# A change to a kernel

A Trainium2 kernel in Tile for eight cores. Each change is traced through the code before it is run; then its result is given, and at the end why.

## The reference

~~~python
import math
import jax, jax.numpy as jnp
from jax import lax
import numpy as np
D_MODEL = 1024
BATCH = 1
SEQ = 256
DEPTH = 2
RET_HEADS = 4
RET_QK_DIM = D_MODEL // RET_HEADS
RET_V_DIM = 2 * RET_QK_DIM
RET_QK_TOTAL = RET_HEADS * RET_QK_DIM
RET_V_TOTAL = RET_HEADS * RET_V_DIM
RET_IN_COLS = 2 * RET_QK_TOTAL + 2 * RET_V_TOTAL
RET_CHUNK = 128
ROPE_BASE = 10000.0
CONV_WIDTH = 3
D_FF = 7 * D_MODEL // 2
N_EXPERTS = 8
TOP_K = 2
NORM_EPS = 1e-6
kernel_name = "hybrid_retention_shortconv_moe"
def _rmsnorm(x, g):
    xf = x.astype(jnp.float32)
    y = xf * lax.rsqrt(jnp.mean(xf * xf, axis=-1, keepdims=True) + NORM_EPS)
    return (y * g.astype(jnp.float32)).astype(x.dtype)
def _rotary(t, pos):
    d = t.shape[-1]
    inv_freq = ROPE_BASE ** (-jnp.arange(0, d, 2, dtype=jnp.float32) / d)
    ang = pos[:, None] * inv_freq[None, :]
    cos = jnp.cos(ang)[None, :, None, :]
    sin = jnp.sin(ang)[None, :, None, :]
    t1, t2 = t[..., : d // 2], t[..., d // 2:]
    return jnp.concatenate([t1 * cos - t2 * sin, t1 * sin + t2 * cos], axis=-1)
def _retention(xn, w_in, w_out):
    b, s, _ = xn.shape
    proj = (xn @ w_in).astype(jnp.float32)
    q = proj[..., :RET_QK_TOTAL].reshape(b, s, RET_HEADS, RET_QK_DIM)
    k = proj[..., RET_QK_TOTAL:2 * RET_QK_TOTAL].reshape(b, s, RET_HEADS, RET_QK_DIM)
    v = proj[..., 2 * RET_QK_TOTAL:2 * RET_QK_TOTAL + RET_V_TOTAL].reshape(b, s, RET_HEADS, RET_V_DIM)
    g = proj[..., 2 * RET_QK_TOTAL + RET_V_TOTAL:]
    pos = jnp.arange(s, dtype=jnp.float32)
    q = _rotary(q, pos)
    k = _rotary(k, pos) * (RET_QK_DIM ** -0.5)
    nc = s // RET_CHUNK
    def to_chunks(t):
        return t.reshape(b, nc, RET_CHUNK, RET_HEADS, t.shape[-1]).transpose(1, 0, 3, 2, 4)
    qc, kc, vc = to_chunks(q), to_chunks(k), to_chunks(v)
    log_gamma = jnp.log(1.0 - 2.0 ** (-5.0 - jnp.arange(RET_HEADS, dtype=jnp.float32)))
    idx = jnp.arange(RET_CHUNK, dtype=jnp.float32)
    diff = idx[:, None] - idx[None, :]
    causal = diff >= 0
    intra_decay = jnp.where(causal[None], jnp.exp(jnp.where(causal, diff, 0.0)[None] * log_gamma[:, None, None]), 0.0)
    q_decay = jnp.exp((idx[None, :] + 1.0) * log_gamma[:, None])
    k_decay = jnp.exp((RET_CHUNK - 1.0 - idx[None, :]) * log_gamma[:, None])
    chunk_decay = jnp.exp(RET_CHUNK * log_gamma)
    def step(state, inp):
        q_i, k_i, v_i = inp
        scores = jnp.einsum('bhid,bhjd->bhij', q_i, k_i) * intra_decay[None]
        inner = jnp.einsum('bhij,bhje->bhie', scores, v_i)
        cross = jnp.einsum('bhid,bhde->bhie', q_i * q_decay[None, :, :, None], state)
        new_state = state * chunk_decay[None, :, None, None] + jnp.einsum(
            'bhjd,bhje->bhde', k_i * k_decay[None, :, :, None], v_i)
        return new_state, inner + cross
    state0 = jnp.zeros((b, RET_HEADS, RET_QK_DIM, RET_V_DIM), jnp.float32)
    _, o = lax.scan(step, state0, (qc, kc, vc))
    o = o.transpose(1, 0, 3, 2, 4).reshape(b, s, RET_HEADS, RET_V_DIM)
    o = o * lax.rsqrt(jnp.mean(o * o, axis=-1, keepdims=True) + NORM_EPS)
    o = jax.nn.silu(g) * o.reshape(b, s, RET_V_TOTAL)
    return o.astype(xn.dtype) @ w_out
def _short_conv(xn, w_in, w_conv, w_out):
    s = xn.shape[1]
    proj = xn @ w_in
    gate_b = proj[..., :D_MODEL]
    gate_c = proj[..., D_MODEL:2 * D_MODEL]
    h = proj[..., 2 * D_MODEL:]
    u = (gate_c * h).astype(jnp.float32)
    u_pad = jnp.pad(u, ((0, 0), (CONV_WIDTH - 1, 0), (0, 0)))
    wc = w_conv.astype(jnp.float32)
    y = sum(wc[j][None, None, :] * u_pad[:, j:j + s, :] for j in range(CONV_WIDTH))
    y = gate_b.astype(jnp.float32) * y
    return y.astype(xn.dtype) @ w_out
def _swiglu(xn, w_gate, w_up, w_down):
    return (jax.nn.silu(xn @ w_gate) * (xn @ w_up)) @ w_down
def _moe_swiglu(xn, w_router, w_gate_e, w_up_e, w_down_e):
    b, s, d = xn.shape
    t = xn.reshape(b * s, d)
    logits = (t @ w_router).astype(jnp.float32)
    top_vals, top_idx = lax.top_k(logits, TOP_K)
    top_w = jax.nn.softmax(top_vals, axis=-1)
    gates = jnp.sum(jax.nn.one_hot(top_idx, N_EXPERTS, dtype=jnp.float32) * top_w[..., None], axis=1)
    out = jnp.zeros((b * s, d), jnp.float32)
    for e in range(N_EXPERTS):
        h = jax.nn.silu(t @ w_gate_e[e]) * (t @ w_up_e[e])
        out = out + gates[:, e:e + 1] * (h @ w_down_e[e]).astype(jnp.float32)
    return out.astype(xn.dtype).reshape(b, s, d)
def setup_float32(seed: int = 0) -> dict:
    key = jax.random.key(0)
    ks = jax.random.split(key, 24)
    def w(k, shape, fan_in):
        return jax.random.normal(k, shape, jnp.float32) * (fan_in ** -0.5)
    def gain(k):
        return 1.0 + 0.02 * jax.random.normal(k, (D_MODEL,), jnp.float32)
    return {
        "x": jax.random.normal(ks[0], (BATCH, SEQ, D_MODEL), jnp.float32),
        "norm_mix0": gain(ks[1]),
        "ret_w_in": w(ks[2], (D_MODEL, RET_IN_COLS), D_MODEL),
        "ret_w_out": w(ks[3], (RET_V_TOTAL, D_MODEL), RET_V_TOTAL),
        "norm_ffn0": gain(ks[4]),
        "ffn_w_gate": w(ks[5], (D_MODEL, D_FF), D_MODEL),
        "ffn_w_up": w(ks[6], (D_MODEL, D_FF), D_MODEL),
        "ffn_w_down": w(ks[7], (D_FF, D_MODEL), D_FF),
        "norm_mix1": gain(ks[8]),
        "conv_w_in": w(ks[9], (D_MODEL, 3 * D_MODEL), D_MODEL),
        "conv_w": w(ks[10], (CONV_WIDTH, D_MODEL), CONV_WIDTH),
        "conv_w_out": w(ks[11], (D_MODEL, D_MODEL), D_MODEL),
        "norm_ffn1": gain(ks[12]),
        "moe_router": w(ks[13], (D_MODEL, N_EXPERTS), D_MODEL),
        "moe_w_gate": w(ks[14], (N_EXPERTS, D_MODEL, D_FF), D_MODEL),
        "moe_w_up": w(ks[15], (N_EXPERTS, D_MODEL, D_FF), D_MODEL),
        "moe_w_down": w(ks[16], (N_EXPERTS, D_FF, D_MODEL), D_FF),
        "norm_final": gain(ks[17]),
    }
def reference_float32(x, norm_mix0, ret_w_in, ret_w_out, norm_ffn0, ffn_w_gate, ffn_w_up, ffn_w_down,
              norm_mix1, conv_w_in, conv_w, conv_w_out, norm_ffn1, moe_router, moe_w_gate,
              moe_w_up, moe_w_down, norm_final):
    mixer_params = [(norm_mix0, ret_w_in, ret_w_out), (norm_mix1, conv_w_in, conv_w, conv_w_out)]
    ffn_params = [(norm_ffn0, ffn_w_gate, ffn_w_up, ffn_w_down),
                  (norm_ffn1, moe_router, moe_w_gate, moe_w_up, moe_w_down)]
    h = x
    for i in range(DEPTH):
        mp = mixer_params[i]
        if i % 2 == 0:
            h = h + _retention(_rmsnorm(h, mp[0]), mp[1], mp[2])
        else:
            h = h + _short_conv(_rmsnorm(h, mp[0]), mp[1], mp[2], mp[3])
        fp = ffn_params[i]
        if i % 2 == 0:
            h = h + _swiglu(_rmsnorm(h, fp[0]), fp[1], fp[2], fp[3])
        else:
            h = h + _moe_swiglu(_rmsnorm(h, fp[0]), fp[1], fp[2], fp[3], fp[4])
    return _rmsnorm(h, norm_final)
_drawn_inputs = setup_float32
def setup_float32(seed=0):
    import zlib
    import numpy as np
    out = dict(_drawn_inputs(seed))
    spreads = {}
    factors = {}
    for name, (base, spread) in spreads.items():
        noise = np.random.default_rng([zlib.crc32(name.encode()), seed]).standard_normal(out[name].shape)
        drawn = base * np.exp(spread * noise) if base else spread * noise
        out[name] = __import__('jax').numpy.asarray(drawn.astype(out[name].dtype))
    for name, factor in factors.items():
        out[name] = (out[name] * factor).astype(out[name].dtype)
    return out
def setup_inputs():
    return {k: jnp.asarray(v).astype(jnp.bfloat16) for k, v in setup_float32(0).items()}
def reference(**inputs):
    out = reference_float32(**{k: v.astype(jnp.float32) for k, v in inputs.items()})
    return jax.tree.map(lambda v: v.astype(jnp.bfloat16), out)
~~~

## The kernel

This version passes the check below. Parts that the changes do not touch are left out, as marked.

~~~python
import numpy as np
import ml_dtypes
from concourse import mybir
import concourse.bass as bass
BF = mybir.dt.bfloat16
HF = mybir.dt.float16
F32 = mybir.dt.float32
I32 = mybir.dt.int32
U32 = mybir.dt.uint32
ALU = mybir.AluOpType
ACT = mybir.ActivationFunctionType
AX = mybir.AxisListType
CORES = ("core_a", "core_b", "hbm")
EPS = 1e-6
SYNC = mybir.DependencyInfo(mybir.DependencyClass.Sync, mybir.DependencyReason.DATA)
D = 1024
FF = 3584
def input_shard_spec():
    return {
        "ret_w_out": (CORES, None),
        "norm_ffn0": (CORES,),
        "ffn_w_gate": (None, CORES),
# ... lines 23 to 51 left out
def kernel(tc, ins, outs):
    nc = tc.nc
    tabs = [nc.inline_tensor(t, name=f"tab{i}") for i, t in enumerate(_tables())]
    with tc.sbuf_pool(name="persist", bufs=1) as P, tc.sbuf_pool(name="big", bufs=1) as BP:
        bufs = [
            P.tile([128, 2, 8, 128], HF, name="rX"),
            P.tile([128, 2, 8, 128], HF, name="gX"),
            P.tile([128, 8, 2, 128], BF, name="h3all"),
            P.tile([8, 256], BF, name="ssr"),
            P.tile([8, 256], F32, name="ss1"),
            P.tile([8, 256], F32, name="ss2"),
            P.tile([128, 8, 18], F32, name="lgr"),
# ... lines 64 to 67 left out
def _body(tc, ins, out, cc, P, BP, bufs, tabs):
    nc = tc.nc
    V, S, G, T, Y = nc.vector, nc.scalar, nc.gpsimd, nc.tensor, nc.sync
    x = ins["x"]
    sems = list(cc.sems)
    rX, gX, h3all, ssr, ss1, ss2, lgr = bufs
    rope_d, dec_d, hot_d, sel_d = tabs
    def quarters(t):
        v = t[:].rearrange("p a b c -> p (a b c)").bitcast(BF)
        return [v[:, q * 512:(q + 1) * 512].rearrange("p (r f) -> p r f", r=8) for q in range(4)]
    mr, fin = quarters(rX), quarters(gX)
    WGU = 16384
    E0 = 7 * WGU
    R4, R5, R6 = 4 * WGU, 5 * WGU, 6 * WGU
    place = {
        "wq": E0, "wro": E0 + 16384, "wfg": E0 + 20480, "wfd": E0 + 34816, "wci": E0 + 43008, "wco": E0 + 49152,
        "t1": R6, "t2": R6 + 2048, "xn": R4, "sg": R6 + 6144, "qk": R6 + 8192, "diag": R6 + 10240,
        "junk": R6 + 13312,
        "x_sb": R5, "xT": R5 + 4096, "v": R5 + 8192, "osq": R5 + 9216, "aT": R5 + 10240, "orb": R5 + 11264,
        "rope": R5 + 12288, "dec": R5 + 13312, "sT": R5 + 13824, "orow": R5 + 14592, "xo": R5 + 15104,
        "tg": E0 + 1024, "ts": E0 + 3072, "hh": E0 + 5120, "rg1": E0, "inv1": E0 + 7168, "rb1": E0 + 8192,
        "r2": E0 + 9216, "cg": E0 + 10240, "u": E0 + 11264, "yv": E0 + 12320, "yb": E0 + 13344, "yT": E0 + 14368,
        "h3s": E0 + 14880, "lgs": E0 + 15392,
        "xTo": E0 + 13344, "rg0": R6 + 4096, "inv0": R6 + 5120, "f1": R6 + 12288, "rtmp": E0 + 15488, "gfr": R4 + 4096, "hT": E0, "wd0": E0 + 16384, "wd1": E0 + 30720, "wd2": 0, "wd3": WGU, "hgf": E0 + 45056, "yt": E0 + 49152,
    }
    def sb(shape, dt, name, bufs=1, tag=None):
        if name in place:
            return BP.tile(shape, dt, name=name, offset=place[name], tag=name, bufs=bufs)
        return P.tile(shape, dt, name=name, tag=tag or name, bufs=bufs)
    def xch(dst, src, **kw):
        sem = sems.pop(0)
        inc = cc.remote_dma_broadcast_einops(dst, src, remote_sem=sem, **kw)
        cc.wait_inc(sem, inc, acquire=[dst])
    def a2a(dst, src):
        xch(dst, src, rearrange="R P S F -> S P R F")
    def ag(dst, src):
        xch(dst, src, repeat="R p f -> S p R f")
    def ag_rows(dst, src):
        xch(dst, src, repeat="R p f -> S (R p) f")
    queue = []
    def ld(dst, src, w=6):
        i = Y.dma_start(out=dst, in_=src)
        if len(queue) >= w:
            tc.add_manual_dep(i.ins, queue[-w].name, SYNC, reason="bounded prefetch queue")
        queue.append(i.ins)
    x_src = x[0].rearrange("(h p) d -> p h d", p=128)
    x_sb = sb([128, 2, 1024], BF, "x_sb")
# ... lines 115 to 117 left out
        Y.dma_start(out=x_sb[:, h, :], in_=x_src[:, h, :])
    S.dma_start(out=gl0[:], in_=ins["norm_mix0"].rearrange("(k p) -> k p", p=128))
    wro = sb([128, 2, 1024], BF, "wro")
    Y.dma_start(out=wro[:, 0, :], in_=ins["ret_w_out"][0:128, :])
    pid = Y.partition_id()
    hd = pid // 2
    wq = sb([128, 8, 1024], BF, "wq")
    win = ins["ret_w_in"].rearrange("(k p) c -> p k c", p=128)
    rope = sb([128, 2, 256], HF, "rope")
    dec = sb([128, 256], HF, "dec")
    sel = sb([8, 128], BF, "sel")
    xo = sb([128, 2, 128], BF, "xo")
    wfg = sb([128, 8, 896], BF, "wfg")
    wfd = sb([112, 4, 1024], BF, "wfd")
    wci = sb([128, 8, 384], BF, "wci")
    wco = sb([128, 1024], BF, "wco")
    rtr = sb([128, 8], BF, "rtr")
    hot = sb([128, 16], F32, "hot")
    gfr = sb([1, 1024], BF, "gfr")
    offs = [1024 + hd * 256, hd * 256, 2048 + pid * 256, 4096 + pid * 256]
    for j, o in enumerate(offs):
        for kh in range(2):
            Y.dma_start(out=wq[:, kh * 4:kh * 4 + 4, j * 256:(j + 1) * 256], in_=win[:, kh * 4:kh * 4 + 4, bass.ds(o, 256)])
        if j == 0:
            Y.dma_start(out=rope[:], in_=rope_d[:, :].rearrange("p (a b) -> p a b", a=2))
        if j == 1:
            Y.dma_start(out=dec[:], in_=dec_d[bass.ds(pid * 128, 128), :])
    Y.dma_start(out=wro[:, 1, :], in_=ins["ret_w_out"][128:256, :])
    Y.dma_start(out=sel[:], in_=sel_d[bass.ds(pid * 8, 8), :])
    Y.dma_start(out=xo[:], in_=x_src[:, :, bass.ds(pid * 128, 128)])
    gsrc = ins["ffn_w_gate"].rearrange("(k p) c -> p k c", p=128)
    usrc = ins["ffn_w_up"].rearrange("(k p) c -> p k c", p=128)
    for k in range(0, 8, 2):
        ld(wfg[:, k:k + 2, 0:448], gsrc[:, k:k + 2, :], 4)
# ... lines 152 to 164 left out
    def load_gu(c):
        t = BP.tile([128, 8, 2, 512], BF, name=f"wgu{c}", offset=c * WGU, tag=f"wgu{c}")
        wgu.append(t)
        for k in range(8):
            ld(t[:, k, 0, :], wgs[:, k, c * 512:(c + 1) * 512])
            ld(t[:, k, 1, :], wus[:, k, c * 512:(c + 1) * 512])
    for c in range(4):
        load_gu(c)
    ident = sb([128, 128], BF, "ident")
# ... lines 174 to 177 left out
    ones = sb([128, 128], BF, "ones")
# ... lines 179 to 182 left out
    zer = sb([128, 512], BF, "zer")
    V.memset(zer[:], 0.0)
    G.memset(identf[:], 0.0)
    G.affine_select(out=identf[:], in_=identf[:], compare_op=ALU.not_equal, fill=1.0, base=0, pattern=[[-1, 128]], channel_multiplier=1)
# ... lines 187 to 193 left out
    G.affine_select(out=upper[:], in_=upper[:], compare_op=ALU.is_ge, fill=1.0, base=0, pattern=[[-1, 128]], channel_multiplier=1)
    G.iota(iota[:], pattern=[[1, 256]], base=0, channel_multiplier=0, allow_small_or_imprecise_dtypes=True)
    G.tensor_scalar(ident8[:], identf[:], 0.125, None, op0=ALU.mult)
    G.dma_start(out=gl[0:8, :], in_=ins["norm_ffn1"].rearrange("(k p) -> k p", p=128))
    G.dma_start(out=gl[8:9, :], in_=ins["norm_ffn0"].rearrange("(o d) -> o d", o=1))
    G.dma_start(out=gl[9:10, :], in_=ins["norm_mix1"].rearrange("(o d) -> o d", o=1))
    G.dma_start(out=gl[10:13, :], in_=ins["conv_w"][:, :])
    G.dma_start(out=gfr[:], in_=ins["norm_final"].rearrange("(o d) -> o d", o=1))
    G.dma_start(out=rtr[:], in_=ins["moe_router"][:, :])
    scr = sb([128, 1], F32, "scr")
    def rsqrt(o, i, scale=1.0):
        S.activation(o, i, ACT.Abs_reciprocal_sqrt, scale=scale, bias=epst[:])
    def preload(f):
        S.activation(scr[:], epst[:], f)
    xTo = sb([128, 256], F32, "xTo")
    h1T = sb([128, 256], F32, "h1T")
    h2T = sb([128, 256], F32, "h2T")
    h3T = sb([128, 256], F32, "h3T")
    hg = sb([128, 256], HF, "hg")
    sqT = sb([128, 256], F32, "sqT")
    ssrow = sb([1, 256], F32, "ssrow")
    rbc = sb([128, 256], F32, "rbc")
    gfin = sb([128, 1024], BF, "gfin")
    g8 = sb([128, 24], F32, "g8")
    rtg = sb([128, 8], F32, "rtg")
    with tc.psum_pool(name="pw", bufs=1) as PW:
        psa = tc.psum_pool(name="psa", bufs=7)
        PS = psa.__enter__()
        wt = PW.tile([128, 512], F32, name="wt")
        def ps():
            return PS.tile([128, 512], F32, name="ps", tag="ps")
        def psb():
            return PS.tile([128, 1024], BF, name="psb", tag="ps")
        def warm(n):
            for _ in range(n):
                T.matmul(wt[:], zer[:, 0:128], zer[:], start=True, stop=True)
# ... lines 230 to 238 left out
        def psh():
            return PS.tile([128, 1024], HF, name="psh", tag="ps")
# ... lines 241 to 264 left out
        diag = sb([128, 2, 256], F32, "diag")
        G.tensor_scalar(inv[:], ssq[:], 1.0 / D, EPS, op0=ALU.mult, op1=ALU.add)
        G.tensor_tensor(inv[:], inv[:], rt[:], op=ALU.mult)
        for h in range(2):
            G.tensor_scalar(diag[:, 0, h * 128:(h + 1) * 128], identf[:], rt[:, h:h + 1], None, op0=ALU.mult)
            G.tensor_scalar(diag[:, 1, h * 128:(h + 1) * 128], identf[:], inv[:, h:h + 1], None, op0=ALU.mult)
        def proj(col, pdst, c0):
            for i, k in enumerate((0, 4, 1, 5, 2, 6, 3, 7)):
                T.matmul(pdst[:, c0:c0 + 256], wq[:, k, col:col + 128], xT[:, k, :], start=(i == 0), stop=(i == 7))
        qk = sb([128, 2, 2, 256], HF, "qk")
        t1 = sb([128, 2, 256], F32, "t1")
        t2 = sb([128, 2, 256], F32, "t2")
        cos = rope[:, 0:1, :].to_broadcast([128, 2, 256])
        sin = rope[:, 1:2, :].to_broadcast([128, 2, 256])
        for w in range(2):
# ... lines 280 to 294 left out
        for dt in range(2):
            T.matmul(pS[:, 0:256], qk[:, 0, dt, 0:128], qk[:, 1, dt, :], start=(dt == 0), stop=(dt == 1))
        for dt in range(2):
            T.matmul(pS[:, 256:384], qk[:, 0, dt, 128:256], qk[:, 1, dt, 128:256], start=(dt == 0), stop=(dt == 1))
        sT = sb([128, 384], HF, "sT")
        V.scalar_tensor_tensor(sT[:, 0:256], pS[:, 0:256], 1.0 / 16, dec[:], op0=ALU.mult, op1=ALU.mult)
        V.scalar_tensor_tensor(sT[:, 256:384], pS[:, 256:384], 1.0 / 16, dec[:, 0:128], op0=ALU.mult, op1=ALU.mult)
        pgt = ps()
        for dt in range(2):
            proj(768 + dt * 128, pgt, dt * 256)
        sg = sb([128, 2, 256], F32, "sg")
        S.activation(sg[:], pgt[:].rearrange("p (a b) -> p a b", a=2), ACT.Silu)
        osq = sb([128, 2, 256], BF, "osq")
        aT = sb([128, 2, 256], HF, "aT")
        orow = sb([1, 256], BF, "orow")
        pos_ = []
        H = [slice(0, 128), slice(128, 256)]
        for h in range(2):
            po = ps()
            pos_.append(po[:, 0:256].rearrange("p (a b) -> p a b", a=2))
            for e in range(2):
                es = slice(e * 128, (e + 1) * 128)
                T.matmul(po[:, es], v[:, 0, es], sT[:, H[h]], start=True, stop=(h == 0))
                if h:
                    T.matmul(po[:, es], v[:, 1, es], sT[:, 256:384], start=False, stop=True)
        for h in range(2):
            S.activation(osq[:, :, H[h]], pos_[h], ACT.Square)
            V.tensor_tensor(aT[:, :, H[h]], sg[:, :, H[h]], pos_[h], op=ALU.mult)
        preload(ACT.Abs_reciprocal_sqrt)
        pss = ps()
        for e in range(2):
            T.matmul(pss[0:1, 0:256], ones[:, 0:1], osq[:, e, :], start=(e == 0), stop=(e == 1))
        V.tensor_copy(orow[:], pss[0:1, 0:256])
        ag_rows(ssr[:], orow[:])
        sgo = sb([128, 2, 8, 128], HF, "sgo", tag="b4")
        orb = sb([128, 256], F32, "orb")
        def banks():
            return [ps(), ps()]
        def col(pp_, r):
            return pp_[r // 4][:, (r % 4) * 128:(r % 4 + 1) * 128]
        def v4(t):
            return t[:].rearrange("p (a b) -> p a b", a=4)
        def bc(t, h, n, parts=128):
            return t[0:parts, H[h]].unsqueeze(1).to_broadcast([parts, n, 128])
        pyo = []
        for h in range(2):
            py = banks()
            pyo.append(py)
            for r in range(8):
                for e in range(2):
                    T.matmul(col(py, r), wro[:, e, r * 128:(r + 1) * 128], aT[:, e, H[h]], start=(e == 0), stop=(e == 1))
        prb = ps()
        T.matmul(prb[:, 0:256], sel[:], ssr[:], start=True, stop=True)
        rsqrt(orb[:], prb[:, 0:256])
        for h in range(2):
            for b in range(2):
                V.tensor_tensor(sgo[:, h, b * 4:b * 4 + 4, :], v4(pyo[h][b]), bc(orb, h, 4), op=ALU.mult)
            a2a(rX[:, h], sgo[:, h])
        ptx = psb()
        for h in range(2):
            T.transpose(ptx[:, h * 128:(h + 1) * 128], xo[:, h, :], ident[:])
        T.transpose(ptx[:, 256:269], gl[:], ident[0:13, 0:13])
        S.copy(g8[:, 8:21], ptx[:, 256:269])
        S.copy(xTo[:], ptx[:, 0:256])
        pr = ps()
        T.matmul(pr[:], onesf[:], diag[:].rearrange("p a b -> p (a b)"), start=True, stop=True)
        rg0 = sb([128, 256], F32, "rg0")
        inv0 = sb([128, 256], F32, "inv0")
        S.activation(rg0[:], pr[:, 0:256], ACT.Copy, scale=g8[:, 16:17])
        S.copy(inv0[:], pr[:, 256:512])
        for j in range(2):
            pf = ps()
            T.matmul(pf[:], ones[0:1, :], gfr[:, j * 512:(j + 1) * 512], start=True, stop=True)
            S.copy(gfin[:, j * 512:(j + 1) * 512], pf[:])
        for c in range(4, 6):
            load_gu(c)
        warm(2)
        def psum8(h):
            p = ps()
            for r in range(8):
                T.matmul(p[:, 0:128], identh[:], rX[:, h, r, :], start=(r == 0), stop=(r == 7))
            return p
        def ssum(hT_, dst_ss, h):
            S.activation(sqT[:, H[h]], hT_[:, H[h]], ACT.Square)
            p = ps()
            T.matmul(p[0:1, 0:128], onesf[:, 0:1], sqT[:, H[h]], start=True, stop=True)
            S.copy(ssrow[:, H[h]], p[0:1, 0:128])
            ag_rows(dst_ss[:, H[h]], ssrow[:, H[h]])
        def rstd(ss, h, scale, prev, r=None):
            p2 = ps()
            T.matmul(p2[:, 0:128], onesd[:], ss[:, H[h]], start=True, stop=True)
            rr = r if r is not None else sb([128, 256], F32, "rtmp")
            rsqrt(rr[:, H[h]], p2[:, 0:128])
            V.tensor_tensor(scale[:, H[h]], rr[:, H[h]], prev[:, H[h]], op=ALU.mult)
            return p2
        def res1(h):
            p = psum8(h)
            V.tensor_tensor(h1T[:, H[h]], p[:, 0:128], xTo[:, H[h]], op=ALU.add)
            V.tensor_tensor(hg[:, H[h]], h1T[:, H[h]], rg0[:, H[h]], op=ALU.mult)
            ag(gX[:, h], hg[:, H[h]])
        rg1 = sb([128, 256], F32, "rg1")
        inv1 = sb([128, 256], F32, "inv1")
        f1 = sb([128, 256], F32, "f1")
        res1(0)
        res1(1)
        ssum(h1T, ss1, 0)
        ssum(h1T, ss1, 1)
        warm(1)
        hh = sb([112, 2, 4, 128], HF, "hh")
        tgs = {}
        def gu(h, mm):
            pgu = ps()
            for j in range(2):
                m = mm * 2 + j
                for w in range(2):
                    c = w * 448 + m * 112
                    for k in range(8):
                        T.matmul(pgu[0:112, (j * 2 + w) * 128:(j * 2 + w + 1) * 128], wfg[:, k, c:c + 112], gX[:, h, k, :],
                                 start=(k == 0), stop=(k == 7))
            tgs[h, mm] = pgu[0:112, :].rearrange("p (j w f) -> p j w f", j=2, w=2)
        def act(h, mm):
            pv4 = tgs[h, mm]
            tg = sb([112, 2, 2, 128], F32, "tg")
            ts_ = sb([112, 2, 128], F32, "ts", bufs=2)
            V.tensor_tensor(tg[:].rearrange("p j w f -> p (j w) f"), pv4.rearrange("p j w f -> p (j w) f"), bc(f1, h, 4, 112), op=ALU.mult)
            S.activation(ts_[:], tg[:, :, 0, :], ACT.Silu)
            V.tensor_tensor(hh[:, h, mm * 2:mm * 2 + 2, :], ts_[:], tg[:, :, 1, :], op=ALU.mult)
        sg2 = sb([128, 2, 8, 128], HF, "sg2", tag="b4")
        def evac8(dst, py):
            S.copy(dst[:, 0:4, :], v4(py[0]))
            V.tensor_copy(dst[:, 4:8, :], v4(py[1]))
        def down_half(h, py, rs):
            for r in rs:
                for k in range(4):
                    T.matmul(col(py, r), wfd[:, k, r * 128:(r + 1) * 128], hh[:, h, k, :], start=(k == 0), stop=(k == 3))
        def down(h):
            py = banks()
            down_half(h, py, range(8))
            evac8(sg2[:, h], py)
            a2a(rX[:, h], sg2[:, h])
        def res2(h):
            p = psum8(h)
            V.tensor_tensor(h2T[:, H[h]], p[:, 0:128], h1T[:, H[h]], op=ALU.add)
            V.tensor_tensor(hg[:, H[h]], h2T[:, H[h]], rg1[:, H[h]], op=ALU.mult)
            ag(gX[:, h], hg[:, H[h]])
# ... lines 440 to 471 left out
        def conv_in(h):
            pc = ps()
            for j in (1, 2, 0):
                for k in range(8):
                    T.matmul(pc[:, j * 128:(j + 1) * 128], wci[:, k, j * 128:(j + 1) * 128], gX[:, h, k, :], start=(k == 0), stop=(k == 7))
            return pc
        def conv_raw(h, pc):
            S.copy(cg[:, H[h]], pc[:, 128:256])
            V.tensor_tensor(cg[:, H[h]], cg[:, H[h]], pc[:, 256:384], op=ALU.mult)
        def conv_mid(h, pc):
            hs = H[h]
            b0 = h * 128
            S.activation(r2[:, hs], rb1[:, hs], ACT.Square)
            V.tensor_tensor(yb[:, hs], pc[:, 0:128], rb1[:, hs], op=ALU.mult)
            V.tensor_tensor(u[:, b0 + 2:b0 + 130], cg[:, hs], r2[:, hs], op=ALU.mult)
            V.tensor_scalar(yv[:, hs], u[:, b0 + 2:b0 + 130], g8[:, 20:21], None, op0=ALU.mult)
            V.scalar_tensor_tensor(yv[:, hs], u[:, b0 + 1:b0 + 129], g8[:, 19:20], yv[:, hs], op0=ALU.mult, op1=ALU.add)
            V.scalar_tensor_tensor(yv[:, hs], u[:, b0:b0 + 128], g8[:, 18:19], yv[:, hs], op0=ALU.mult, op1=ALU.add)
            V.tensor_tensor(yT[:, hs], yv[:, hs], yb[:, hs], op=ALU.mult)
        def conv_out(h):
            py = banks()
            for r in range(8):
                T.matmul(col(py, r), wco[:, r * 128:(r + 1) * 128], yT[:, H[h]], start=True, stop=True)
            evac8(sg3[:, h], py)
            a2a(rX[:, h], sg3[:, h])
        pcA = conv_in(0)
        conv_raw(0, pcA)
        res2(1)
        rstd(ss2, 0, rb1, inv1)
        conv_mid(0, pcA)
        ssum(h2T, ss2, 1)
        conv_out(0)
        warm(1)
        pcB = conv_in(1)
        conv_raw(1, pcB)
        rstd(ss2, 1, rb1, inv1)
        conv_mid(1, pcB)
        warm(4)
        conv_out(1)
        gown = sb([128, 1], F32, "gown")
        gj = sb([128, 8], F32, "gj")
        V.tensor_tensor(gj[:], g8[:, 8:16], hot[:, 0:8], op=ALU.mult)
        V.tensor_reduce(gown[:], gj[:], axis=AX.X, op=ALU.add)
        V.tensor_scalar(rtg[:], rtr[:], gown[:], None, op0=ALU.mult)
        for h in range(2):
# ... lines 517 to 535 left out
        psa.__exit__(None, None, None)
        psb_ = tc.psum_pool(name="psb", bufs=1, reuse_waits="tile")
        PB = psb_.__enter__()
        def ps():
            return PB.tile([128, 512], F32, name="ps", tag="ps", bufs=2)
        def psb():
            return PB.tile([128, 1024], BF, name="psb", tag="ps", bufs=2)
        dd = [PB.tile([128, 512], F32, name=f"dd{i}") for i in range(5)]
# ... lines 544 to 572 left out
        cnt = sb([128, 1], I32, "cnt")
        mrs = sb([128, 2], F32, "mrs")
        V.tensor_tensor(mk[:], tm[:, :, 0], tm[:, :, 1], op=ALU.add)
        V.tensor_tensor(mrs[:], mk[:], rsd, op=ALU.mult)
        V.tensor_scalar(cnt[:], pp[:, 4:5], 1.0, None, op0=ALU.max)
        V.tensor_copy(pos[:], pp[:, 0:2])
        onehot = sb([128, 2, 256], BF, "onehot")
        for h in range(2):
            V.tensor_scalar(onehot[:, h, :], iota[:], pos[:, h:h + 1], mrs[:, h:h + 1], op0=ALU.is_equal, op1=ALU.mult)
        cntv = T.value_load(cnt[0:1, 0:1], min_val=1, max_val=256)
        sr = T.shape_register(4)
        T.move_shape([sr], [[(1, cntv)]])
        def dyn(ap):
            return ap.shape_from_register(sr)
# ... lines 587 to 600 left out
        wd = [sb([128, 28, 256], BF, f"wd{q}") for q in range(2)]
        hT = sb([128, 28, 256], BF, "hT")
        wds = ins["moe_w_down"][0].rearrange("(k p) d -> p k d", p=128)
        def load_wd(q):
            for k2 in range(14):
                ld(wd[q][:, k2 * 2:k2 * 2 + 2, :], wds[:, k2 * 2:k2 * 2 + 2, q * 256:(q + 1) * 256])
# ... lines 607 to 614 left out
        for m in range(28):
# ... lines 616 to 620 left out
            ts_ = sb([128, 256], F32, "mts", bufs=3)
            S.activation(ts_[:], t[:, 0:256], ACT.Silu)
            V.tensor_tensor(hT[:, m, :], ts_[:], t[:, 256:512], op=ALU.mult)
            if m % 4 == 3 and m < 8:
                wd.append(sb([128, 28, 256], BF, f"wd{len(wd)}"))
                load_wd(len(wd) - 1)
            if m in (4, 6):
                h = (m - 4) // 2
                V.tensor_tensor(lj[:], lgv[:, h, 0:8], hot[:, 0:8], op=ALU.mult)
                V.tensor_reduce(le[:, h:h + 1], lj[:], axis=AX.X, op=ALU.add)
            if m == 8:
                V.scalar_tensor_tensor(z[:], le[:], 2.0, top[:, :, 0], op0=ALU.mult, op1=ALU.subtract)
# ... lines 633 to 642 left out
            if m == 22:
                pq = psb()
                for st in range(2):
                    for h in range(2):
                        T.transpose(pq[:, st * 256 + h * 128:st * 256 + (h + 1) * 128], pgm[:, h, st * 128:(st + 1) * 128], ident[:])
                V.tensor_copy(gs[:], pq[:, 0:512].rearrange("p (a b) -> p a b", a=2))
        preload(ACT.Abs_reciprocal_sqrt)
        hgf = sb([128, 2, 1024], BF, "hgf")
        sqs = sb([128, 2, 4], F32, "sqs")
        jk = sb([128, 256], BF, "jk")
        def reduce_gather(q):
            h4 = sb([128, 64], BF, "h4", bufs=2)
            with nc.allow_low_precision(reason="bf16 hidden state"):
                V.tensor_reduce(h4[:], mr[q].rearrange("p r f -> p f r"), axis=AX.X, op=ALU.add)
            ag(fin[q], h4[:])
        def post(q, eng):
            fv = fin[q].rearrange("p r (h j) -> p h r j", h=2)
            for h in range(2):
                S.activation(jk[:].rearrange("p (r j) -> p r j", r=8), fv[:, h], ACT.Square, accum_out=sqs[:, h, q:q + 1])
                eng.tensor_tensor(hgf[:, h, q * 256:(q + 1) * 256].rearrange("p (r j) -> p r j", r=8), fv[:, h],
                                  gfin[:, q * 256:(q + 1) * 256].rearrange("p (r j) -> p r j", r=8), op=ALU.mult)
        snds = {}
        def down_mm(q, ks):
            pyy = dd[3:5] if q % 2 else dd[0:2]
            for k in ks:
                for dt in range(2):
                    T.matmul(dyn(pyy[dt][:, 0:256]), wd[q][:, k, dt * 128:(dt + 1) * 128],
                             dyn(hT[:, k, :]), start=(k == 0), stop=(k == 27))
        def down_evac(q):
            pyy = dd[3:5] if q % 2 else dd[0:2]
            yt = sb([128, 2, 256], BF, "yt", bufs=2)
            S.copy(yt[:, 0, :], pyy[0][:, 0:256])
            V.tensor_copy(yt[:, 1, :], pyy[1][:, 0:256])
            return yt
        def turn(yt):
            y = sb([128, 2, 256], BF, "y", bufs=2)
            for st in range(2):
                pt = psb()
                for dt in range(2):
                    T.transpose(pt[:, dt * 128:dt * 128 + 128], yt[:, dt, st * 128:(st + 1) * 128], ident[:])
                if st:
                    S.copy(y[:, 1, :], pt[:, 0:256])
                else:
                    V.tensor_copy(y[:, 0, :], pt[:, 0:256])
            return y
        def scatter(q, y):
            snd = sb([128, 8, 64], BF, "snd", bufs=2)
            sv = snd[:].rearrange("p s (h j) -> p s h j", h=2)
            pos = [ps(), ps()]
            for h in range(2):
                T.matmul(pos[h][:, 0:256], ident8[:], h3all[:, 2 * q:2 * q + 2, h, :], start=True, stop=False)
            for h in range(2):
                for st in range(2):
                    T.matmul(pos[h][:, 0:256], gs[:, st, h * 128:(h + 1) * 128], y[:, st, :], start=False, stop=(st == 1))
                src = pos[h][:, 0:256].rearrange("p (s j) -> p s j", s=8)
                if h:
                    S.copy(sv[:, :, h, :], src)
                else:
                    V.tensor_copy(sv[:, :, h, :], src)
            a2a(mr[q], snd[:])
        def reduce_pe(q):
            h4 = sb([128, 64], BF, "h4", bufs=2)
            p = ps()
            for r in range(8):
                T.matmul(p[:, 0:64], ident[:], mr[q][:, r, :], start=(r == 0), stop=(r == 7))
            S.copy(h4[:], p[:, 0:64])
            ag(fin[q], h4[:])
        down_mm(0, range(28))
        yt = down_evac(0)
        for q in range(1, 4):
            down_mm(q, range(0, 10))
            y = turn(yt)
            down_mm(q, range(10, 20))
            scatter(q - 1, y)
            if q == 3:
                reduce_gather(0)
            down_mm(q, range(20, 28))
            yt = down_evac(q)
        scatter(3, turn(yt))
        reduce_pe(1)
        reduce_pe(2)
        post(0, V)
        reduce_gather(3)
        post(1, V)
        post(2, V)
        post(3, V)
        sf = sb([128, 2], F32, "sf")
        V.tensor_reduce(sf[:], sqs[:], axis=AX.X, op=ALU.add)
        rsqrt(sf[:], sf[:], 1.0 / D)
        for h in range(2):
            for j in range(2):
                js = slice(j * 512, (j + 1) * 512)
                V.tensor_scalar(hgf[:, h, js], hgf[:, h, js], sf[:, h:h + 1], None, op0=ALU.mult)
                (Y if j == 0 else S).dma_start(out=out[0, h * 128:(h + 1) * 128, js], in_=hgf[:, h, js])
        psb_.__exit__(None, None, None)
~~~

## The check

Each version is built for the chip and then run in the instruction-level simulator with its race detector on. The run must end, and the outputs must be finite and agree with the reference within bounds. A version can fail by a data race, a semaphore race, a deadlock, NaN or inf, wrong values, a read of memory that it has not written, or a refusal by the build. The simulator fills memory that was never written with NaN and refuses most reads of bytes that still belong to an earlier tile. Tile gives a tile its slot at its first write; tiles of one tag take their slots in the order in which the code first writes them, while other ready work may be reordered; a deadlock over slots is found when the kernel is built.

## Change 1, to the kernel above

~~~diff
--- before.py
+++ after.py
@@ -55,7 +55,7 @@
     with tc.sbuf_pool(name="persist", bufs=1) as P, tc.sbuf_pool(name="big", bufs=1) as BP:
         bufs = [
             P.tile([128, 2, 8, 128], HF, name="rX"),
-            P.tile([128, 2, 8, 128], HF, name="gX"),
+            P.tile([128, 2112], HF, name="gX"),
             P.tile([128, 8, 2, 128], BF, name="h3all"),
             P.tile([8, 256], BF, name="ssr"),
             P.tile([8, 256], F32, name="ss1"),
@@ -70,12 +70,15 @@
     V, S, G, T, Y = nc.vector, nc.scalar, nc.gpsimd, nc.tensor, nc.sync
     x = ins["x"]
     sems = list(cc.sems)
-    rX, gX, h3all, ssr, ss1, ss2, lgr = bufs
+    rX, gXt, h3all, ssr, ss1, ss2, lgr = bufs
+    gX = gXt[:, 0:2048].rearrange("p (a b c) -> p a b c", a=2, b=8)
     rope_d, dec_d, hot_d, sel_d = tabs
-    def quarters(t):
-        v = t[:].rearrange("p a b c -> p (a b c)").bitcast(BF)
-        return [v[:, q * 512:(q + 1) * 512].rearrange("p (r f) -> p r f", r=8) for q in range(4)]
-    mr, fin = quarters(rX), quarters(gX)
+    mflat = rX[:].rearrange("p a b c -> p (a b c)").bitcast(BF)
+    fflat = gXt[:].bitcast(BF)
+    mr = [mflat[:, 0:1536].rearrange("p (r f) -> p r f", r=8), mflat[:, 1536:2048].rearrange("p (r f) -> p r f", r=8)]
+    f32flat = gXt[:].bitcast(F32)
+    fin32 = [f32flat[:, 0:784].rearrange("p (r f) -> p r f", r=8), f32flat[:, 784:1056].rearrange("p (r f) -> p r f", r=8)]
+    fin = [fflat[:, 0:1568].rearrange("p (r f) -> p r f", r=8), fflat[:, 1568:2112].rearrange("p (r f) -> p r f", r=8)]
     WGU = 16384
     E0 = 7 * WGU
     R4, R5, R6 = 4 * WGU, 5 * WGU, 6 * WGU
@@ -88,7 +91,7 @@
         "tg": E0 + 1024, "ts": E0 + 3072, "hh": E0 + 5120, "rg1": E0, "inv1": E0 + 7168, "rb1": E0 + 8192,
         "r2": E0 + 9216, "cg": E0 + 10240, "u": E0 + 11264, "yv": E0 + 12320, "yb": E0 + 13344, "yT": E0 + 14368,
         "h3s": E0 + 14880, "lgs": E0 + 15392,
-        "xTo": E0 + 13344, "rg0": R6 + 4096, "inv0": R6 + 5120, "f1": R6 + 12288, "rtmp": E0 + 15488, "gfr": R4 + 4096, "hT": E0, "wd0": E0 + 16384, "wd1": E0 + 30720, "wd2": 0, "wd3": WGU, "hgf": E0 + 45056, "yt": E0 + 49152,
+        "xTo": E0 + 13344, "rg0": R6 + 4096, "inv0": R6 + 5120, "f1": R6 + 12288, "rtmp": E0 + 15488, "gfr": R4 + 4096, "hT": E0, "wd0": E0 + 16384, "wd1": E0 + 30720, "wd2": 0, "wd3": WGU, "hgf": E0 + 45056, "yt": E0 + 49152, "snd0": R4, "snd1": R4 + 3072,
     }
     def sb(shape, dt, name, bufs=1, tag=None):
         if name in place:
@@ -126,14 +129,14 @@
     rope = sb([128, 2, 256], HF, "rope")
     dec = sb([128, 256], HF, "dec")
     sel = sb([8, 128], BF, "sel")
-    xo = sb([128, 2, 128], BF, "xo")
+    ppid = T.partition_id()
     wfg = sb([128, 8, 896], BF, "wfg")
     wfd = sb([112, 4, 1024], BF, "wfd")
     wci = sb([128, 8, 384], BF, "wci")
     wco = sb([128, 1024], BF, "wco")
     rtr = sb([128, 8], BF, "rtr")
     hot = sb([128, 16], F32, "hot")
-    gfr = sb([1, 1024], BF, "gfr")
+    gfr = sb([1, 4, 32], BF, "gfr")
     offs = [1024 + hd * 256, hd * 256, 2048 + pid * 256, 4096 + pid * 256]
     for j, o in enumerate(offs):
         for kh in range(2):
@@ -143,8 +146,8 @@
         if j == 1:
             Y.dma_start(out=dec[:], in_=dec_d[bass.ds(pid * 128, 128), :])
     Y.dma_start(out=wro[:, 1, :], in_=ins["ret_w_out"][128:256, :])
+    Y.dma_start(out=gfr[:], in_=ins["norm_final"].rearrange("(o q c) -> o q c", o=1, q=4)[:, :, bass.ds(pid * 32, 32)])
     Y.dma_start(out=sel[:], in_=sel_d[bass.ds(pid * 8, 8), :])
-    Y.dma_start(out=xo[:], in_=x_src[:, :, bass.ds(pid * 128, 128)])
     gsrc = ins["ffn_w_gate"].rearrange("(k p) c -> p k c", p=128)
     usrc = ins["ffn_w_up"].rearrange("(k p) c -> p k c", p=128)
     for k in range(0, 8, 2):
@@ -198,7 +201,6 @@
     G.dma_start(out=gl[8:9, :], in_=ins["norm_ffn0"].rearrange("(o d) -> o d", o=1))
     G.dma_start(out=gl[9:10, :], in_=ins["norm_mix1"].rearrange("(o d) -> o d", o=1))
     G.dma_start(out=gl[10:13, :], in_=ins["conv_w"][:, :])
-    G.dma_start(out=gfr[:], in_=ins["norm_final"].rearrange("(o d) -> o d", o=1))
     G.dma_start(out=rtr[:], in_=ins["moe_router"][:, :])
     scr = sb([128, 1], F32, "scr")
     def rsqrt(o, i, scale=1.0):
@@ -213,7 +215,7 @@
     sqT = sb([128, 256], F32, "sqT")
     ssrow = sb([1, 256], F32, "ssrow")
     rbc = sb([128, 256], F32, "rbc")
-    gfin = sb([128, 1024], BF, "gfin")
+    gfin = sb([128, 4, 1, 32], F32, "gfin")
     g8 = sb([128, 24], F32, "g8")
     rtg = sb([128, 8], F32, "rtg")
     with tc.psum_pool(name="pw", bufs=1) as PW:
@@ -268,8 +270,8 @@
         for h in range(2):
             G.tensor_scalar(diag[:, 0, h * 128:(h + 1) * 128], identf[:], rt[:, h:h + 1], None, op0=ALU.mult)
             G.tensor_scalar(diag[:, 1, h * 128:(h + 1) * 128], identf[:], inv[:, h:h + 1], None, op0=ALU.mult)
-        def proj(col, pdst, c0):
-            for i, k in enumerate((0, 4, 1, 5, 2, 6, 3, 7)):
+        def proj(col, pdst, c0, lo=0, hi=8):
+            for i, k in list(enumerate((0, 4, 1, 5, 2, 6, 3, 7)))[lo:hi]:
                 T.matmul(pdst[:, c0:c0 + 256], wq[:, k, col:col + 128], xT[:, k, :], start=(i == 0), stop=(i == 7))
         qk = sb([128, 2, 2, 256], HF, "qk")
         t1 = sb([128, 2, 256], F32, "t1")
@@ -299,11 +301,9 @@
         sT = sb([128, 384], HF, "sT")
         V.scalar_tensor_tensor(sT[:, 0:256], pS[:, 0:256], 1.0 / 16, dec[:], op0=ALU.mult, op1=ALU.mult)
         V.scalar_tensor_tensor(sT[:, 256:384], pS[:, 256:384], 1.0 / 16, dec[:, 0:128], op0=ALU.mult, op1=ALU.mult)
-        pgt = ps()
-        for dt in range(2):
-            proj(768 + dt * 128, pgt, dt * 256)
+        pgt = [ps(), ps()]
+        proj(768, pgt[0], 0)
         sg = sb([128, 2, 256], F32, "sg")
-        S.activation(sg[:], pgt[:].rearrange("p (a b) -> p a b", a=2), ACT.Silu)
         osq = sb([128, 2, 256], BF, "osq")
         aT = sb([128, 2, 256], HF, "aT")
         orow = sb([1, 256], BF, "orow")
@@ -317,15 +317,19 @@
                 T.matmul(po[:, es], v[:, 0, es], sT[:, H[h]], start=True, stop=(h == 0))
                 if h:
                     T.matmul(po[:, es], v[:, 1, es], sT[:, 256:384], start=False, stop=True)
-        for h in range(2):
             S.activation(osq[:, :, H[h]], pos_[h], ACT.Square)
-            V.tensor_tensor(aT[:, :, H[h]], sg[:, :, H[h]], pos_[h], op=ALU.mult)
-        preload(ACT.Abs_reciprocal_sqrt)
+        S.activation(sg[:, 0, :], pgt[0][:, 0:256], ACT.Silu)
+        proj(896, pgt[1], 0, 0, 5)
         pss = ps()
         for e in range(2):
             T.matmul(pss[0:1, 0:256], ones[:, 0:1], osq[:, e, :], start=(e == 0), stop=(e == 1))
         V.tensor_copy(orow[:], pss[0:1, 0:256])
         ag_rows(ssr[:], orow[:])
+        proj(896, pgt[1], 0, 5, 8)
+        S.activation(sg[:, 1, :], pgt[1][:, 0:256], ACT.Silu)
+        for h in range(2):
+            V.tensor_tensor(aT[:, :, H[h]], sg[:, :, H[h]], pos_[h], op=ALU.mult)
+        preload(ACT.Abs_reciprocal_sqrt)
         sgo = sb([128, 2, 8, 128], HF, "sgo", tag="b4")
         orb = sb([128, 256], F32, "orb")
         def banks():
@@ -336,23 +340,24 @@
             return t[:].rearrange("p (a b) -> p a b", a=4)
         def bc(t, h, n, parts=128):
             return t[0:parts, H[h]].unsqueeze(1).to_broadcast([parts, n, 128])
-        pyo = []
-        for h in range(2):
-            py = banks()
-            pyo.append(py)
-            for r in range(8):
+        pyo = [banks(), banks()]
+        def out_proj(h, rs):
+            for r in rs:
                 for e in range(2):
-                    T.matmul(col(py, r), wro[:, e, r * 128:(r + 1) * 128], aT[:, e, H[h]], start=(e == 0), stop=(e == 1))
+                    T.matmul(col(pyo[h], r), wro[:, e, r * 128:(r + 1) * 128], aT[:, e, H[h]], start=(e == 0), stop=(e == 1))
+        out_proj(0, range(8))
+        out_proj(1, range(4))
         prb = ps()
         T.matmul(prb[:, 0:256], sel[:], ssr[:], start=True, stop=True)
         rsqrt(orb[:], prb[:, 0:256])
+        out_proj(1, range(4, 8))
         for h in range(2):
             for b in range(2):
                 V.tensor_tensor(sgo[:, h, b * 4:b * 4 + 4, :], v4(pyo[h][b]), bc(orb, h, 4), op=ALU.mult)
             a2a(rX[:, h], sgo[:, h])
         ptx = psb()
         for h in range(2):
-            T.transpose(ptx[:, h * 128:(h + 1) * 128], xo[:, h, :], ident[:])
+            T.transpose(ptx[:, h * 128:(h + 1) * 128], x_sb[:, h, bass.ds(ppid * 128, 128)], ident[:])
         T.transpose(ptx[:, 256:269], gl[:], ident[0:13, 0:13])
         S.copy(g8[:, 8:21], ptx[:, 256:269])
         S.copy(xTo[:], ptx[:, 0:256])
@@ -362,10 +367,9 @@
         inv0 = sb([128, 256], F32, "inv0")
         S.activation(rg0[:], pr[:, 0:256], ACT.Copy, scale=g8[:, 16:17])
         S.copy(inv0[:], pr[:, 256:512])
-        for j in range(2):
-            pf = ps()
-            T.matmul(pf[:], ones[0:1, :], gfr[:, j * 512:(j + 1) * 512], start=True, stop=True)
-            S.copy(gfin[:, j * 512:(j + 1) * 512], pf[:])
+        pf = ps()
+        T.matmul(pf[:, 0:128], ones[0:1, :], gfr[:].rearrange("o q c -> o (q c)"), start=True, stop=True)
+        S.copy(gfin[:].rearrange("p q o c -> p (q o c)"), pf[:, 0:128])
         for c in range(4, 6):
             load_gu(c)
         warm(2)
@@ -396,10 +400,10 @@
         inv1 = sb([128, 256], F32, "inv1")
         f1 = sb([128, 256], F32, "f1")
         res1(0)
+        warm(4)
         res1(1)
         ssum(h1T, ss1, 0)
         ssum(h1T, ss1, 1)
-        warm(1)
         hh = sb([112, 2, 4, 128], HF, "hh")
         tgs = {}
         def gu(h, mm):
@@ -496,17 +500,18 @@
             a2a(rX[:, h], sg3[:, h])
         pcA = conv_in(0)
         conv_raw(0, pcA)
+        warm(2)
         res2(1)
         rstd(ss2, 0, rb1, inv1)
+        ssum(h2T, ss2, 1)
         conv_mid(0, pcA)
-        ssum(h2T, ss2, 1)
-        conv_out(0)
-        warm(1)
+        warm(4)
         pcB = conv_in(1)
         conv_raw(1, pcB)
+        conv_out(0)
         rstd(ss2, 1, rb1, inv1)
         conv_mid(1, pcB)
-        warm(4)
+        warm(3)
         conv_out(1)
         gown = sb([128, 1], F32, "gown")
         gj = sb([128, 8], F32, "gj")
@@ -576,6 +581,7 @@
         V.tensor_tensor(mrs[:], mk[:], rsd, op=ALU.mult)
         V.tensor_scalar(cnt[:], pp[:, 4:5], 1.0, None, op0=ALU.max)
         V.tensor_copy(pos[:], pp[:, 0:2])
+        cntf = sb([128, 1], F32, "cntf")
         onehot = sb([128, 2, 256], BF, "onehot")
         for h in range(2):
             V.tensor_scalar(onehot[:, h, :], iota[:], pos[:, h:h + 1], mrs[:, h:h + 1], op0=ALU.is_equal, op1=ALU.mult)
@@ -624,6 +630,8 @@
             if m % 4 == 3 and m < 8:
                 wd.append(sb([128, 28, 256], BF, f"wd{len(wd)}"))
                 load_wd(len(wd) - 1)
+            if m == 3:
+                V.tensor_scalar(cntf[:], cnt[:], 128.5, None, op0=ALU.is_gt)
             if m in (4, 6):
                 h = (m - 4) // 2
                 V.tensor_tensor(lj[:], lgv[:, h, 0:8], hot[:, 0:8], op=ALU.mult)
@@ -648,20 +656,27 @@
                 V.tensor_copy(gs[:], pq[:, 0:512].rearrange("p (a b) -> p a b", a=2))
         preload(ACT.Abs_reciprocal_sqrt)
         hgf = sb([128, 2, 1024], BF, "hgf")
-        sqs = sb([128, 2, 4], F32, "sqs")
-        jk = sb([128, 256], BF, "jk")
-        def reduce_gather(q):
-            h4 = sb([128, 64], BF, "h4", bufs=2)
-            with nc.allow_low_precision(reason="bf16 hidden state"):
-                V.tensor_reduce(h4[:], mr[q].rearrange("p r f -> p f r"), axis=AX.X, op=ALU.add)
-            ag(fin[q], h4[:])
-        def post(q, eng):
-            fv = fin[q].rearrange("p r (h j) -> p h r j", h=2)
+        sqs = sb([128, 2, 2], F32, "sqs")
+        jk = sb([128, 3, 32], BF, "jk")
+        cnt2 = sb([128, 1], I32, "cnt2")
+        V.tensor_scalar(cnt2[:], cntf[:], 255.0, 1.0, op0=ALU.mult, op1=ALU.add)
+        def reduce(i):
+            n = (3, 1)[i]
+            h4 = sb([128, n * 32 + 2], F32, f"h4{i}")
+            ss = h4[:, n * 32:n * 32 + 2]
+            p = ps()
+            for r in range(8):
+                T.matmul(p[:, 0:n * 64], ident[:], mr[i][:, r, :], start=(r == 0), stop=(r == 7))
+            pv = p[:, 0:n * 64].rearrange("p (q h j) -> p q h j", q=n, h=2)
             for h in range(2):
-                S.activation(jk[:].rearrange("p (r j) -> p r j", r=8), fv[:, h], ACT.Square, accum_out=sqs[:, h, q:q + 1])
-                eng.tensor_tensor(hgf[:, h, q * 256:(q + 1) * 256].rearrange("p (r j) -> p r j", r=8), fv[:, h],
-                                  gfin[:, q * 256:(q + 1) * 256].rearrange("p (r j) -> p r j", r=8), op=ALU.mult)
-        snds = {}
+                S.activation(jk[:, 0:n, :], pv[:, :, h, :], ACT.Square, accum_out=ss[:, h:h + 1])
+            V.tensor_tensor(h4[:, 0:n * 32].bitcast(BF).rearrange("p (q h j) -> p q h j", q=n, h=2), pv,
+                            gfin[:, i * 3:i * 3 + n].to_broadcast([128, n, 2, 32]), op=ALU.mult)
+            ag(fin32[i], h4[:])
+        def sums(i):
+            n = (3, 1)[i]
+            V.tensor_reduce(sqs[:, i, :], fin32[i][:, :, n * 32:n * 32 + 2].rearrange("p r h -> p h r"), axis=AX.X, op=ALU.add)
+        snds = [sb([128, 8, (3, 1)[i] * 64], BF, f"snd{i}") for i in range(2)]
         def down_mm(q, ks):
             pyy = dd[3:5] if q % 2 else dd[0:2]
             for k in ks:
@@ -686,8 +701,8 @@
                     V.tensor_copy(y[:, 0, :], pt[:, 0:256])
             return y
         def scatter(q, y):
-            snd = sb([128, 8, 64], BF, "snd", bufs=2)
-            sv = snd[:].rearrange("p s (h j) -> p s h j", h=2)
+            snd = snds[q // 3]
+            sv = snd[:, :, (q % 3) * 64:(q % 3) * 64 + 64].rearrange("p s (h j) -> p s h j", h=2)
             pos = [ps(), ps()]
             for h in range(2):
                 T.matmul(pos[h][:, 0:256], ident8[:], h3all[:, 2 * q:2 * q + 2, h, :], start=True, stop=False)
@@ -699,39 +714,58 @@
                     S.copy(sv[:, :, h, :], src)
                 else:
                     V.tensor_copy(sv[:, :, h, :], src)
-            a2a(mr[q], snd[:])
-        def reduce_pe(q):
-            h4 = sb([128, 64], BF, "h4", bufs=2)
-            p = ps()
-            for r in range(8):
-                T.matmul(p[:, 0:64], ident[:], mr[q][:, r, :], start=(r == 0), stop=(r == 7))
-            S.copy(h4[:], p[:, 0:64])
-            ag(fin[q], h4[:])
+            if q >= 2:
+                a2a(mr[q - 2], snd[:])
+        def down3_mm(ks):
+            for k in ks:
+                T.matmul(dd[3][:, 0:256], hT[:, k, 0:128], wd[3][:, k, :], start=(k == 0), stop=(k == 27))
+                T.matmul(dd[4][:, 0:256].shape_from_register(sr2), hT[:, k, 128:256],
+                         wd[3][:, k, :].shape_from_register(sr2), start=False, stop=(k == 27), skip_group_check=True)
         down_mm(0, range(28))
         yt = down_evac(0)
-        for q in range(1, 4):
+        for q in range(1, 3):
             down_mm(q, range(0, 10))
             y = turn(yt)
             down_mm(q, range(10, 20))
             scatter(q - 1, y)
-            if q == 3:
-                reduce_gather(0)
             down_mm(q, range(20, 28))
             yt = down_evac(q)
-        scatter(3, turn(yt))
-        reduce_pe(1)
-        reduce_pe(2)
-        post(0, V)
-        reduce_gather(3)
-        post(1, V)
-        post(2, V)
-        post(3, V)
+        sr2 = T.shape_register(4)
+        T.move_shape([sr2], [[(1, T.value_load(cnt2[0:1, 0:1], min_val=1, max_val=256))]])
+        T.matmul(dd[4][:, 0:256], zer[:, 0:128], zer[:, 0:256], start=True, stop=False, skip_group_check=True)
+        down3_mm(range(0, 8))
+        y = turn(yt)
+        down3_mm(range(8, 16))
+        scatter(2, y)
+        down3_mm(range(16, 28))
+        y = sb([128, 2, 256], BF, "y", bufs=2)
+        V.tensor_copy(y[:, 0, :], dd[3][:, 0:256])
+        S.copy(y[:, 1, :], dd[4][:, 0:256])
+        scatter(3, y)
+        reduce(0)
+        reduce(1)
+        sums(0)
+        sums(1)
         sf = sb([128, 2], F32, "sf")
-        V.tensor_reduce(sf[:], sqs[:], axis=AX.X, op=ALU.add)
+        V.tensor_tensor(sf[:], sqs[:, 0, :], sqs[:, 1, :], op=ALU.add)
         rsqrt(sf[:], sf[:], 1.0 / D)
-        for h in range(2):
-            for j in range(2):
-                js = slice(j * 512, (j + 1) * 512)
-                V.tensor_scalar(hgf[:, h, js], hgf[:, h, js], sf[:, h:h + 1], None, op0=ALU.mult)
-                (Y if j == 0 else S).dma_start(out=out[0, h * 128:(h + 1) * 128, js], in_=hgf[:, h, js])
+        def final(eng, h, qs):
+            q0, q1 = qs
+            i = q0 // 3
+            src = fin[i][:, :, (q0 - 3 * i) * 64:(q1 - 3 * i) * 64].rearrange("p r (q h j) -> p q h r j", h=2, j=32)[:, :, h]
+            dst = hgf[:, h, q0 * 256:q1 * 256].rearrange("p (q r j) -> p q r j", r=8, j=32)
+            if eng is S:
+                S.activation(dst, src, ACT.Copy, scale=sf[:, h:h + 1])
+            else:
+                eng.tensor_scalar(dst, src, sf[:, h:h + 1], None, op0=ALU.mult)
+        def store(eng, h, j):
+            eng.dma_start(out=out[0, h * 128:(h + 1) * 128, j * 512:(j + 1) * 512], in_=hgf[:, h, j * 512:(j + 1) * 512])
+        final(V, 0, (0, 2))
+        store(Y, 0, 0)
+        final(S, 1, (0, 2))
+        store(S, 1, 0)
+        for h in range(2):
+            final(V, h, (2, 3))
+            final(V, h, (3, 4))
+            store(Y, h, 1)
         psb_.__exit__(None, None, None)
~~~

### Trace

1. The hunks in order.
   - gX becomes a flat `[128, 2112]` HF tile with a 4-D view. `mr` becomes two parts of rX, and `fin`/`fin32` are BF and F32 views of gXt.
   - `snd0`, `snd1` get places at R4 and R4+3072.
   - `xo` goes; PE reads `x_sb` at `ppid`. `gfr` becomes this core's 128 gains, loaded on Y; `gfin` becomes `[128,4,1,32]` F32.
   - `proj` is split, `pgt` takes two banks, and `aT` comes later. `out_proj` is split around `prb`.
   - Warm-ups move; `conv_out(0)` now follows `conv_in(1)`.
   - `cntf`, `cnt2`, `sr2` are added; quarter 3 uses `down3_mm`.
   - Two all-to-alls and two gathers replace four of each; the final scaling is rewritten.

2. Do the new gX views fit? 2112 HF elements are 4224 bytes, or 1056 F32. `fin32[0]` is 784 = 8×98 and `fin32[1]` is 272 = 8×34, ending at 1056. `h4` is `n*32+2`: 98 for n=3 and 34 for n=1. The BF views have 196 and 68 per source, whose first 192 and 64 are data. `mr` is 1536 = 8×192 plus 512 = 8×64, all 2048 of rX. Each shape agrees with its exchange.

3. May a peer overwrite live rX or gX? A peer's `ag(fin32[0], h4[:])` follows its `reduce(0)`, which reads `mr[0]` and so needs this core's snd0. That send follows `scatter(2, y)`, far behind the conv_in matmuls that read gX. For `mr[0]` the peer's send uses h3all data gathered from this core, which this core forms after its rX sums; the send now happens later than the old quarter 0 send. Each `xch` pops its own semaphore, so fewer exchanges leave no shared count.

4. Does the moved `conv_out(0)` write rX[:,0] too early on a peer? It needs `conv_mid(0, pcA)`, hence `rstd(ss2, 0, rb1, inv1)`, hence every peer's row sum of h2T half 0, computed from the peer's finished sum of rX[:,0]. Half 1 has the same chain through `ssum(h2T, ss2, 1)`, which stands after `res2(1)`. The convolution's carry across halves reads u columns 128 and 129, written by `conv_mid(0, pcA)` before `conv_mid(1, pcB)`. That closes.

5. Can the seven "ps" slots deadlock? First writes run pgt0, po0, po1, pgt1, pss, py00, py01, then py10, prb, py11, ptx, pr, pf. The eighth, py10, can take pgt0's slot, freed by the Silu of `pgt[0][:, 0:256]`. prb, py11, ptx and pr can take the slots of pss, pgt1, po0 and po1, of which po0 and po1 are freed by the `aT` products that the out_proj matmuls need anyway, and pf can take prb's, freed by the rsqrt into `orb`, whose matmul is already issued. Every release comes before in code. In conv, pcA and pcB are held with a few short tiles and two py banks, within seven.

6. The split accumulation: `proj(896, pgt[1], 0, 0, 5)` has start at i=0, then pss is written in another bank, then i=5..7 continue with stop at 7. The Trainium skill's PSUM page says a first matmul clears bits over its own bank and quadrants only, so pss does not disturb pgt1. `sg[:, 0, :]` and `sg[:, 1, :]` hold columns 768 and 896 as before, and both are written before `aT`.

7. Who writes the bytes at `x_sb[:, h, bass.ds(ppid * 128, 128)]`? The initial x loads do, in the same BF columns that xo fetched. x_sb lies at R5..R5+4096, xT begins at R5+4096, and the next tile there is wgu5. `load_gu(5)` is coded after these transposes, so its first write waits for the release. `ppid` is a PE register, the engine that uses it; 7×128+128 = 1024 stays inside.

8. Gains: the view `(o q c)` with q=4 has c=256, and the slice is `pid*32`, so core r holds column q*256+r*32+j. The output layout `(q r j)` with r=8, j=32 is the same map. gfr needs 256 bytes at R4+4096, past the 4096 of xn. pf writes 128 columns, and all are copied to gfin.

9. snd0 is 8×192×2 = 3072 bytes and snd1 1024, ending at R4+4096 inside wgu4's span. Their first writes come in scatter, after the gate/up loop has read wgu4. Run by q: 0, 1, 2 write columns 0, 64, 128 of snd0 and send at q=2 into mr[0]; q=3 has `q // 3` = 1, column 0, into mr[1]. Every sent byte is written.

10. Count register: cnt is int32, `is_gt` 128.5 gives 0 or 1, and ×255+1 gives 1 or 256, exact in fp32 and within the value_load bounds. cntf is written at m == 3, before cnt2 reads it. The PE read depends on cnt2 through the tile.

11. `down3_mm`: stationary hT `[128,128]`, moving wd[3] `[128,256]`, output tokens × 256 dims, which is what `y[:, st, :]` wants, so no turn is needed. For dd[4] a zero matmul with start=True covers all 256 columns, then 28 with start=False add. With a count of 1 only column 0 receives sums, and 1..255 stay written zeros, so S.copy reads nothing unwritten. With cnt ≤ 128 no real token lies in that half. dd[3] starts at k=0 and is overwritten fully. Both follow the copies in `down_evac(1)` by tile dependencies.

12. Are hT columns beyond cnt a hazard, since they are now stationary data? `V.tensor_tensor(hT[:, m, :], ts_[:], t[:, 256:512]` writes all 256 columns. The fill of t beyond cnt is in left-out lines; the unchanged Silu and product already read it whole. Rows beyond cnt then meet zero selection rows in gs if finite. The old down read only cnt columns of hT, so this is the least visible new read.

13. PB's banks: two "ps" slots, five dd and wt make eight. `scatter` takes two, `turn` two in sequence, and `reduce` one each, with at most 192 columns. The `h4` product has one PSUM input and one SBUF input, legal for VectorE. S and V both read bank p; Tile serializes two engines on one bank.

14. Norm: ss sums 3×32 and 1×32 columns per core, `sums` adds eight cores, and the two parts give 1024 columns, before the gain. `rsqrt(sf[:], sf[:], 1.0 / D)` matches. `final` takes quarters (0,2), (2,3) from fin[0] at offsets 0 and 128, and (3,4) from fin[1] at 0; stores follow by 512 columns. The free patterns have at most three dims.

15. No fault was found. The riskiest access is the dynamic-width accumulation into dd[4] with its full evacuation, closed by the `zer` matmul with start=True over 256 columns. What remains is the unseen fill behind hT and builder treatment of a second shape register. The forecast is a pass.

Verdict before the run: it passes the check (chance of passing: 79 in 100).

### Result

The version passed the check.

## Why change 1 passed

A near version produced NaN or inf:

~~~text
concourse.bass_interp.WorkerFailure: Worker process crashed during simulation: 1 (exit code 1), 2 (exit code 1), 5 (exit code 1), 8 (exit code 1)
Worker 1 raised bass_rust.NonfiniteError: h40_2123 has 1 nan elements, 0.003985969387755102%
(The other workers' errors are in this exception's `raised`, and on stderr.)
~~~

From that version to this one:

~~~diff
--- before.py
+++ after.py
@@ -77,4 +77,6 @@
     fflat = gXt[:].bitcast(BF)
     mr = [mflat[:, 0:1536].rearrange("p (r f) -> p r f", r=8), mflat[:, 1536:2048].rearrange("p (r f) -> p r f", r=8)]
+    f32flat = gXt[:].bitcast(F32)
+    fin32 = [f32flat[:, 0:784].rearrange("p (r f) -> p r f", r=8), f32flat[:, 784:1056].rearrange("p (r f) -> p r f", r=8)]
     fin = [fflat[:, 0:1568].rearrange("p (r f) -> p r f", r=8), fflat[:, 1568:2112].rearrange("p (r f) -> p r f", r=8)]
     WGU = 16384
@@ -661,6 +663,6 @@
         def reduce(i):
             n = (3, 1)[i]
-            h4 = sb([128, n * 64 + 4], BF, f"h4{i}")
-            ss = h4[:, n * 64:n * 64 + 4].bitcast(F32)
+            h4 = sb([128, n * 32 + 2], F32, f"h4{i}")
+            ss = h4[:, n * 32:n * 32 + 2]
             p = ps()
             for r in range(8):
@@ -669,10 +671,10 @@
             for h in range(2):
                 S.activation(jk[:, 0:n, :], pv[:, :, h, :], ACT.Square, accum_out=ss[:, h:h + 1])
-            V.tensor_tensor(h4[:, 0:n * 64].rearrange("p (q h j) -> p q h j", q=n, h=2), pv,
+            V.tensor_tensor(h4[:, 0:n * 32].bitcast(BF).rearrange("p (q h j) -> p q h j", q=n, h=2), pv,
                             gfin[:, i * 3:i * 3 + n].to_broadcast([128, n, 2, 32]), op=ALU.mult)
-            ag(fin[i], h4[:])
+            ag(fin32[i], h4[:])
         def sums(i):
             n = (3, 1)[i]
-            V.tensor_reduce(sqs[:, i, :], fin[i][:, :, n * 64:n * 64 + 4].bitcast(F32).rearrange("p r h -> p h r"), axis=AX.X, op=ALU.add)
+            V.tensor_reduce(sqs[:, i, :], fin32[i][:, :, n * 32:n * 32 + 2].rearrange("p r h -> p h r"), axis=AX.X, op=ALU.add)
         snds = [sb([128, 8, (3, 1)[i] * 64], BF, f"snd{i}") for i in range(2)]
         def down_mm(q, ks):
~~~

The change packs bf16 data and two fp32 row sums of squares into one tile, so the exchange reads fp32 bits under whichever dtype the tile has. The rule comes from the message: the simulator raises `NonfiniteError` on elements of `h40`. Its 0.003985969387755102% is 1 in 25088, which is 128×196: the near version's `[128, n * 64 + 4]` BF tile at n = 3. That tile held the sums through `.bitcast(F32)`, and `ag(fin[i], h4[:])` read all of it as bf16, likely the read that raised. The low half of an fp32 sum holds arbitrary mantissa bits. Taken as bf16, its exponent field can be all ones, about once in 256 if the bits are even; 128 partitions with two sums give 256 such halves per core.

The passing version declares the tile F32 and sends `ag(fin32[i], h4[:])`, so each sum is read as itself. A pair of bf16 data read as one fp32 takes its exponent from the upper bf16, which is finite, so the fp32 is finite. `final` reads `fin[i]` only in its data columns, and `sums` reads the tail through `fin32`. The bytes sent are the same; whether a chip would object to the near version is not run.

The trace in hindsight. The trace did not reach the place where a near version broke. Step 2 counted `fin32`, 98 and 34 F32 per source, and the 192 and 64 data columns correctly, but never asked what those bits mean under each dtype. Step 14 checked the sums and their tail only as arithmetic. The riskiest access it named, dd[4] closed by the `zer` matmul, was sound.

The pass settles two doubts in the simulator: the unseen fill behind hT in step 12 raised nothing, and a second shape register built. Steps 7, 9 and 12 leaned partly on left-out lines (xT's tile, the gate/up loop's reads, the fill of t).

To carry over. When a change packs fp32 values into a tile sent or copied under a narrower float dtype, check that every element is finite under the dtype of each read, since the simulator judges the bits by that dtype.
